# A change to a kernel

A Trainium2 kernel in raw Bass. Each change is traced through the code before it is run; then its result is given, and at the end why.

## The inputs

From the reference program:

~~~python
D_MODEL = 1024
BATCH = 1
SEQ = 512
DEPTH = 2
D_FF = 4 * D_MODEL
NORM_EPS = 1e-6
N_EVEN = (DEPTH + 1) // 2
N_ODD = DEPTH // 2
GDN_HEADS = 8
GDN_HEAD_DIM = 64
GDN_WIDTH = GDN_HEADS * GDN_HEAD_DIM
GDN_CONV = 4
GDN_CHUNK = 64
SC_WIDTH = D_MODEL - GDN_WIDTH
SC_CONV = 3
EVEN_IN = 4 * GDN_WIDTH + 2 * GDN_HEADS + 3 * SC_WIDTH
NSA_HEADS = 16
NSA_HEAD_DIM = D_MODEL // NSA_HEADS
NSA_KV_GROUPS = 4
NSA_HPG = NSA_HEADS // NSA_KV_GROUPS
NSA_KV_WIDTH = NSA_KV_GROUPS * NSA_HEAD_DIM
CMP_BLOCK = 32
CMP_STRIDE = 16
CMP_HIDDEN = 256
SEL_BLOCK = 64
N_SELECT = 16
WINDOW = 512
Q_BLOCK = 128
ODD_IN = NSA_HEADS * NSA_HEAD_DIM + 6 * NSA_KV_WIDTH + 3 * NSA_HEADS
ROPE_THETA = 500000.0
ROPE_DIM = NSA_HEAD_DIM // 4
N_HEADS = D_MODEL // 128
QK_NOPE_DIM = 64
QK_ROPE_DIM = 32
QK_HEAD_DIM = QK_NOPE_DIM + QK_ROPE_DIM
V_HEAD_DIM = 64
ATTN_WIDTH = N_HEADS * V_HEAD_DIM
Q_LORA_RANK = D_MODEL // 4
KV_LORA_RANK = D_MODEL // 4
ROPE_THETA_2 = 10000.0
N_BRANCHES = 2
def setup_inputs(seed=0):
    out = dict(first_inputs(seed))
    for name, value in second_inputs(seed + 1).items():
        if name != "x":
            out[name + "_2"] = value
    return out
def setup_inputs(seed=0):
    import zlib
    import numpy as np
    out = dict(_drawn_inputs(seed))
    spreads = {}
    factors = {'mix_norm': 4.146,
     'mlp_norm': 5.125,
     'final_norm': 5.281,
     'ev_o_norm': 8.0,
     'od_cmp_pos': 3.553,
     'norm_g_2': 4.035,
     'q_latent_g_2': 8.0,
     'kv_latent_g_2': 8.0,
     'w_uq_2': 3.502,
     'q_head_g_2': 8.0,
     'k_head_g_2': 8.0,
     'b_merge_2': 7.545}
    for name, (base, spread) in spreads.items():
        noise = np.random.default_rng([zlib.crc32(name.encode()), seed]).standard_normal(out[name].shape)
        drawn = base * np.exp(spread * noise) if base else spread * noise
        out[name] = jnp.asarray(drawn.astype(out[name].dtype))
    for name, factor in factors.items():
        out[name] = (out[name] * factor).astype(out[name].dtype)
    return out
~~~

## The kernel

This version passes the check below. Parts that the changes do not touch are left out, as marked.

~~~python
import numpy as np
from concourse import mybir
F32 = mybir.dt.float32
F32R = mybir.dt.float32r
BF16 = mybir.dt.bfloat16
ACT = mybir.ActivationFunctionType
ALU = mybir.AluOpType
AX = mybir.AxisListType.X
P = 128
T = 512
D = 1024
KT = D // P
NT = T // P
FF_PARTS = 8
RING = 3
# ... lines 16 to 20 left out
N_CMP = T // 16
# ... lines 22 to 25 left out
FK = T // 2 // P
# ... lines 27 to 42 left out
    at, out = 0, {}
# ... lines 44 to 48 left out
PHASE0, PHASE0_N = columns([("blk64", P), ("triu", P), ("notyet", P)])
PHASE1, PHASE1_N = columns([("causal", P), ("cmp_mask", NT * N_CMP), ("rot", P), ("cos", T), ("sin", T)])
PHASE2, PHASE2_N = columns([("dft_d", 2 * P), ("cos4", T), ("sin4", T), ("blk64_2", P), ("blk32_4", 4)])
# ... lines 52 to 59 left out
AB_ROWS = 40
# ... lines 61 to 75 left out
def constant_arrays():
    f4 = np.float32
    eye, i, j = np.eye(P, dtype=f4), np.arange(P)[None, :], np.arange(P)[:, None]
    common = np.concatenate([eye, np.ones((P, P), f4)], 1)
    phase0 = np.concatenate([
# ... lines 81 to 91 left out
    cos, sin, _ = rope_rows(10000.0, MLA_ROPE, 0, MLA_ROPE)
# ... lines 93 to 95 left out
    phase2 = np.concatenate([np.cos(ang) * norm, -np.sin(ang) * norm, cos, sin, (i // 64 == j // 64).astype(f4),
# ... lines 97 to 99 left out
def stream_of(inp):
    blocks = []
# ... lines 102 to 128 left out
    ab = np.zeros((D, AB_ROWS), w.dtype)
# ... lines 130 to 150 left out
    for key, half in NSA_FRONT:
# ... lines 152 to 190 left out
    def put(name, a, n=0):
        at = PARAMS[name][0] + n
        out[:a.shape[0], at:at + a.shape[1]] = a
# ... lines 194 to 252 left out
    if key[0] in ("kk1", "kk2", "qk"):
        return [(key[0], 2 * key[1] + s) for s in range(2)]
    if key[0] in ("y5", "d5"):
# ... lines 256 to 284 left out
def plan_core():
    block, bank, split, beside, early = {}, {}, {}, {}, set()
    uses, fills, turn, at = [0] * 8, [0] * 8, [0, 0], 0
# ... lines 288 to 290 left out
        take(key, b, key in early or pool == 1 and key[0] not in ("lat", "hs2", "kpe"))
    def take(key, b, announced=True):
        bank[key] = (b, uses[b], fills[b])
# ... lines 294 to 297 left out
        beside[key] = uses[b + 1]
    def gemm(keys, blocks, pool=0, apart=False):
# ... lines 300 to 302 left out
        for key in keys:
# ... lines 304 to 309 left out
        for key in keys:
# ... lines 311 to 325 left out
        key, b = ("tile", layer, part, m), at_blocks(1)
        block[key] = (b, b)
        bank[key] = (m, uses[m], fills[m])
# ... lines 329 to 362 left out
        for i, key in enumerate(keys):
# ... lines 364 to 397 left out
    for ch in range(NT):
# ... lines 399 to 419 left out
    for key, half in NSA_FRONT:
# ... lines 421 to 437 left out
        for key in keys:
# ... lines 439 to 455 left out
        for which in (1, 0):
# ... lines 457 to 489 left out
    sums = [block[key][0] + n for kind in ("up", "gate") for key in block if key[0] == kind for n in range(2)]
    return block, bank, split, beside, early, at, sums
class Core:
    pass
def place(nc, c):
    at = (nc.sbuf_base + 63) // 64 * 64
    top = nc.sbuf_usable_end
    def put(name, shape, offset, dtype=F32):
        size = (4 * int(np.prod(shape[1:])) + 31) // 32 * 32
        assert offset + size <= top, (name, offset + size - top)
        return nc.alloc_sbuf_tensor_at(name, shape, dtype, offset=offset), offset + size
    def aligned(n):
        return (n + 2048 - 1) // 2048 * 2048
    c.tiny, at = put("tiny", [P, 64], at)
# ... lines 504 to 515 stand in the diff
    at_rstd = at
# ... lines 517 to 527 stand in the diff
    c.phase2, _ = put("phase2", [P, PHASE2_N], phase)
    tail = (top - 2 * 32768) // 2048 * 2048
    h, a, local = tail, tail + 32768, at
    c.h_hi, _ = put("h_hi", [P, KT, T], h, F32R)
    c.h_lo, _ = put("h_lo", [P, KT, T], h + 16384, F32R)
    c.a_hi, _ = put("a_hi", [P, KT, T], a, F32R)
    c.a_lo, _ = put("a_lo", [P, KT, T], a + 16384, F32R)
# ... lines 535 to 543 left out
    c.qkv, o = put("qkv", [P, 12, T], local)
    c.wT, _ = put("wT", [P, 4, T], local + 4 * 2048)
    c.u, _ = put("u", [P, 4, T], local + 8 * 2048)
    c.z, o = put("z", [P, 4, T], o)
    c.Ld, _ = put("Ld", [P, GDN_H * NT, BASE], o)
    c.MT, o = put("MT", [P, 2, T], o)
    c.Ls, _ = put("Ls", [P, BASE, BASE], o)
    c.kbe, o = put("kbe", [P, NT, P], o)
    c.vtok, o = put("vtok", [P, NT, P], o)
    c.outer, _ = put("outer", [P, BASE * BASE // 4], o)
    c.Y5, o = put("Y5", [P, 8 * 32], o)
    c.Y6, o = put("Y6", [P, 8 * 64], o)
    c.inv, _ = put("inv", [P, BASE, BASE], o)
    c.invT, _ = put("invT", [P, BASE, BASE], o + 4096)
# ... lines 558 to 561 left out
    c.gc_row, _ = put("gc_row", [P, T], o)
    c.e_row, o = put("e_row", [P, T], o)
# ... lines 564 to 570 left out
    c.AT0, _ = put("AT0", [P, 4, T], a)
    c.AT1, _ = put("AT1", [P, 4, T], a + 16384)
    c.q_lo1, _ = put("q_lo1", [P, 8, T], local, F32R)
    c.q_hi1, _ = put("q_hi1", [P, 8, T], a, F32R)
    c.q, o = put("q", [P, 8, T], local)
    c.keys_lo, _ = put("keys_lo", [P, 2, 2, T], o, F32R)
# ... lines 577 to 602 left out
    c.v2, _ = put("v2", [P, NT, T], local)
    c.z_a, _ = put("z_a", [P, 4, T], o)
    c.z_f, _ = put("z_f", [P, 4, T], o + 8192)
    c.cn_hi, o = put("cn_hi", [P, 4, T], o, F32R)
    c.cn_lo, o = put("cn_lo", [P, 4, T], o, F32R)
    c.d_hi, _ = put("d_hi", [P, FK, FG, 2 * P], o, F32R)
    c.d_lo, _ = put("d_lo", [P, FK, FG, 2 * P], o + 8192, F32R)
    c.q2_r, _ = put("q2_r", [P, MLA_H, T], o, F32R)
    c.q2, o = put("q2", [P, MLA_H, T], o)
    c.k2_r, _ = put("k2_r", [P, 4, T], o, F32R)
    c.k2, o = put("k2", [P, 4, T], o)
    c.k2_pe_r, _ = put("k2_pe_r", [P, 2, T], o, F32R)
    c.k2_pe, o = put("k2_pe", [P, 2, T], o)
    c.k_hi, _ = put("k_hi", [P, 4, T], a, F32R)
    c.q_hi, _ = put("q_hi", [P, 4, T], a + 16384, F32R)
    odd = [put(f"u_odd_{i}", [P, 2, T // 2], o + 2048 * i)[0] for i in range(2)]
    o += 4096
    c.head_t, _ = put("head_t", [P, 2, T], a + 16384)
# ... lines 621 to 625 left out
    c.probT2, _ = put("probT2", [P, 2, 2, T], a + 8192)
    c.kpe, _ = put("kpe", [P, T], a + 8192 + 4096)
    c.k_root, _ = put("k_root", [P, 4, T], a)
    c.kn = [far[:, 0, :], far[:, 1, :], c.probT2[:, 0, 0, :], c.probT2[:, 0, 1, :]]
    assert o <= tail, o - tail
    place_gates(c, put, local, at_rstd, a)
    c.u_f, _ = put("u_f", [P, 4, T], a + 16384 + 8192)
def place_gates(c, put, local, at_rstd, a):
    far = local + 57344
    c.t2_hi, _ = put("t2_hi", [P, PAIRS, 4, HALF], local, F32R)
    low, o = put("t2_lo", [P, 3, 4, HALF], local + 40960, F32R)
    low_far, _ = put("t2_lo_far", [P, 1, 4, HALF], far, F32R)
# ... lines 638 to 645 left out
    at = [at_rstd, at_rstd + 2048, local + 53248, local + 55296, at_rstd + 4096, at_rstd + 6144, far + 4096]
# ... lines 647 to 653 left out
def add_semaphores(nc, ctx, c):
    def sem(name):
        return ctx.enter_context(nc.semaphore(name))
# ... lines 657 to 660 left out
    c.common_loaded = sem("common_loaded")
    c.params_loaded = sem("params_loaded")
    c.params_rest = sem("params_rest")
    c.phase0_loaded = sem("phase0_loaded")
    c.phase1_loaded = sem("phase1_loaded")
    c.phase2_loaded = sem("phase2_loaded")
# ... lines 667 to 680 left out
    c.split_hi = sem("split_hi")
    c.split_lo = sem("split_lo")
    c.vector_step = sem("vector_step")
# ... lines 684 to 689 stand in the diff
    c.rstd_ready = sem("rstd_ready")
    c.final_ready = sem("final_ready")
    c.gain_ready = sem("gain_ready")
# ... lines 693 to 697 left out
    c.g_ln_ready = sem("g_ln_ready")
# ... lines 699 to 746 left out
def prob_count(n, s, b):
    full, rest = divmod(n, len(NSA_STEPS))
    widths = [2 * len(brs) for _, brs in NSA_STEPS]
    return full * sum(widths) + sum(widths[:rest]) + s * len(NSA_ITEMS[n][2]) + b + 1
def program_tensor(pe, nc, c, block, bank, split, beside, early, sum_blocks):
    mm = nc.tensor.matmul
    ident, ones = c.common[:, 0:P], c.common[:, P:2 * P]
    sums = [0]
    def claim(key):
        b, n, _ = bank[key]
        if n:
            pe.wait_ge(c.bank_read[b], n)
        return c.psum[b]
    def claim_pair(key):
        b, n, _ = bank[key]
        if n:
            pe.wait_ge(c.bank_read[b], n)
        if beside[key]:
            pe.wait_ge(c.bank_read[b + 1], beside[key])
# ... lines 766 to 769 left out
        b, n, _ = bank[key]
        pe.wait_ge(c.bank_read[b], n + 1)
    def three(out, w_hi, w_lo, x_hi, x_lo, first, last):
        mm(out, w_hi, x_lo, start=first, stop=False)
        mm(out, w_lo, x_hi, start=False, stop=False)
        return mm(out, w_hi, x_hi, start=False, stop=last)
    def gemm(key, x_hi, x_lo, tile0=0, needs=None, cols=T, view=None, beside=None, width=P):
        out = claim(key)[0:width, 0:cols]
        if view:
            out = view(out)
        for k in range(len(x_hi)):
# ... lines 781 to 790 left out
            elif key in early and k == len(x_hi) - 1:
                ins.then_inc(fill(key), 1)
            if beside:
                beside(k)
    def token_major(keys, x_hi, x_lo, n_in, needs=None, beside=None):
        outs = [claim(key) for key in keys]
        first, last = block[keys[0]]
        for k in range(n_in):
# ... lines 799 to 807 left out
                            k == 0, k == n_in - 1)
            if half:
# ... lines 810 to 815 stand in the diff
            i = sums[0]
            pe.wait_ge(c.sq_ready, i + 1)
            mm(out[0:rows, :], over, c.sq[0:rows, i % 2, :], start=k == 0, stop=k == n - 1).then_inc(c.sq_used, 1)
            sums[0] += 1
    def norm_sum(n):
        i = NORMS.index(n)
        out = claim(("ssq", n))
        read(("squares", n))
        mm(out[:, :], ones, c.norm[:, i % 2, :], start=True, stop=True).then_inc(fill(("ssq", n)), 1)
# ... lines 825 to 830 left out
    def seven(key, half, t_hi, t_lo, w_sums, free=None, ready=None):
# ... lines 832 to 835 left out
        for n, (_, w, x) in enumerate(SEVEN):
# ... lines 837 to 899 left out
    k0 = {n: c.phase0[:, a:a + w] for n, (a, w) in PHASE0.items()}
# ... lines 901 to 946 left out
        for s, ch, n in blocks_of:
# ... lines 948 to 958 left out
        for s, ch, n in blocks_of:
# ... lines 960 to 970 left out
        for s, ch, n in blocks_of:
            ins = mm(out[high, 64 * n:64 * n + 64], c.MT[low, s, ch * P + 64:ch * P + P], c.X[low, n, :], start=True, stop=True)
        ins.then_inc(fill(("y6", p)), 1)
    def inverse_128_out(p):
        out = claim(("d6", p))
        read(("y6", p))
        read(("d5", p, 1))
        for s, ch, n in blocks_of:
# ... lines 979 to 981 left out
    def solved_values(p):
        out = claim(("u", p))
        read(("d6", p))
        read(("vt", p))
        for s, ch, n in blocks_of:
            ins = mm(out[:, 64 * n:64 * n + 64], c.XT[:, s, chunks[ch]], c.vtok[:, ch, pair[s]], start=True, stop=True)
        ins.then_inc(fill(("u", p)), 1)
    def solved_keys(p):
        out = claim(("w", p))
        read(("kt", p))
        for s, ch, n in blocks_of:
            ins = mm(out[pair[s], chunks[ch]], c.kbe[:, ch, pair[s]], c.XT[:, s, chunks[ch]], start=True, stop=True)
        ins.then_inc(fill(("w", p)), 1)
    def beside_tile(t):
# ... lines 996 to 1002 stand in the diff
                    turned(key, {"kt": 4, "vt": 8}[key[0]] + key[1])
                elif key[0] == "y5":
# ... lines 1005 to 1016 left out
                    gates(key)
        return run
    for t, tile in enumerate(GDN_TILES):
# ... lines 1020 to 1027 stand in the diff
        out = c.psum[bank[("o", ch)][0]]
        for h in range(GDN_H):
            p, s = h // 2, h % 2
# ... lines 1031 to 1034 left out
    def step_state(ch):
        out = claim(("ds", ch))
# ... lines 1037 to 1046 left out
    claim(("o", 0))
# ... lines 1048 to 1050 left out
    for ch in range(1, NT):
# ... lines 1052 to 1055 left out
        out = claim(("ws", ch))
        for p in range(4):
            ins = mm(out[:, p * P:p * P + P], c.wT[:, p, t], c.S[:, p, :], start=True, stop=True)
        ins.then_inc(fill(("ws", ch)), 1)
        out = claim(("o", ch))
        if ch == 1:
            pe.wait_ge(c.q_decayed, 4)
        for p in range(4):
            mm(out[:, p * P:p * P + P], c.S[:, p, :], c.qkv[:, p, t], start=p == 0, stop=False, skip_group_check=True)
        sum_squares(("on", ch - 1), k0["blk64"])
        short_half(ch)
        read(("ws", ch))
        if ch < NT - 1:
            step_state(ch)
        step_out(ch)
    short_half(NT)
    sum_squares(("on", NT - 1), k0["blk64"])
    for m in range(NT + 1, KT):
        short_half(m)
    def solved(k):
        pe.wait_ge(c.split_lo, split[("ya", NT - 1)] + 1)
    for m in range(KT):
        gemm(("out", 0, m), a_hi[0:4], a_lo[0:4], tile0=4 * (m % 2), needs=solved if m == 0 else None)
# ... lines 1079 to 1081 left out
    def block_hidden(key, half):
        n, kv, b = 5 * N_CMP, key[1], block[key][half]
        out = c.psum[bank[key][0]] if half else claim(key)
# ... lines 1085 to 1098 left out
    for key, half in NSA_FRONT:
# ... lines 1100 to 1215 left out
    k2 = {n: c.phase2[:, a:a + w] for n, (a, w) in PHASE2.items()}
    for l in range(LAYERS2):
        for name, n in (("ckv", 2), ("cq", 2), ("kpe", 1), ("uf", 4)):
            for i in range(n):
                gemm((name, l, i), h_hi, h_lo, needs=parted("h", 4 + l) if name == "ckv" and i == 0 else None)
                if name == "ckv" and i == 0:
                    norm_sum(5 if l else "final")
                if l == 0 and name == "cq" and i == 1:
# ... lines 1224 to 1230 stand in the diff
        mm(out[:, :], ones[rope_rows_in, :], c.sq[rope_rows_in, sums[0] % 2, :], start=True, stop=True).then_inc(c.sq_used, 1)
        sums[0] += 1
        cn_hi, cn_lo = tiles(c.cn_hi, 4), tiles(c.cn_lo, 4)
        for i in range(4):
# ... lines 1235 to 1244 stand in the diff
                q_sums.append(claim(("hs2", l, "q"))[:, 0:NT * MLA_H].rearrange("p (n h) -> p n h", n=NT))
            for i in range(first, last):
                at = sums[0]
                pe.wait_ge(c.sq_ready, at + 1)
                over, h0, n = (k2["blk32_4"], 4 * i, 4) if i < 2 else (k2["blk64_2"][:, 0:P:64], 2 * (i - 2), 2)
                for qt in range(NT):
                    ins = mm(q_sums[0][:, qt, h0:h0 + n], c.sq[:, at % 2, qt * P:qt * P + P], over, start=i == qt == 0, stop=i == 5 and qt == NT - 1,
                             skip_group_check=True)
                ins.then_inc(c.sq_used, 1)
                sums[0] += 1
        b = block[("v2", l, 0)][0]
        pe.wait_ge(c.w_lo_ready, b + 1)
        for tt in range(NT):
            out, t = claim(("v2", l, tt)), slice(tt * P, tt * P + P)
# ... lines 1259 to 1264 left out
        def scores(quad):
# ... lines 1266 to 1270 left out
            for i in range(2):
                outs.append(claim_pair(keys[i]))
# ... lines 1273 to 1340 left out
        for k in range(FK):
            pe.wait_ge(c.w_lo_ready, first + k + 1)
            slot, last = (first + k) % RING, k == FK - 1
# ... lines 1344 to 1378 left out
    key = {1: ("out", 0, k), 2: ("down", 0, FF_PARTS - 1, k), 3: ("out", 1, k), "final": ("down", 1, FF_PARTS - 1, k),
           5: ("out2", 0, k)}[n]
    b, use, _ = bank[key]
# ... lines 1382 to 1388 left out
    return row.rearrange("p (h c) -> p h c", h=8)
def block_positions(pa):
# ... lines 1391 to 1397 stand in the diff
    eps = pa["eps"]
    count = {"w": 0, "w21": 0, "s_hi": 0, "sq": 0, "used": 0, "rstd": 0, "step": 0, "norm_sq": 0}
    reader = [None, None]
    def weights(upto):
        while count["w"] <= min(upto, n_blocks - 1):
            b = count["w"]
# ... lines 1404 to 1407 left out
            if b in sums:
# ... lines 1409 to 1411 left out
            if b in sums:
                end = 4 * SUM_BLOCK if sums.index(b) % 2 else 3 * SUM_BLOCK
                cols, to = slice(SUM_BLOCK, end), slice(SUM_BLOCK - PAIR_SHIFT, end - PAIR_SHIFT)
                ins = f(c.w_hi[:, b % RING, to], c.raw[:, b % RING, cols], ACT.Copy)
                cols = slice(end, n)
            if cols.start < n:
                ins = f(c.w_hi[:, b % RING, cols], c.raw[:, b % RING, cols], ACT.Copy)
            ins.then_inc(c.w_hi_ready, 1)
            count["w"] += 1
    def w21(b):
# ... lines 1422 to 1428 left out
        if i < UP_SUMS and i % (UP_SUMS // 2) == 0:
            for n in SUM_BANKS:
                act.wait_ge(c.bank_read[n], beside[("mlp", i // (UP_SUMS // 2), n)])
        elif i >= UP_SUMS and (i - UP_SUMS) % (2 * len(GATE_PAIRS)) == 0:
            act.wait_ge(c.split_lo, split[("t2", (i - UP_SUMS) // (2 * len(GATE_PAIRS)), PAIRS - 1)] + 1)
        f(c.psum[SUM_BANKS[0]][:, 0:SUM_BLOCK], c.raw[:, b % RING, 0:SUM_BLOCK], ACT.Copy).then_inc(c.w21_ready, 1)
    def sums_hi(b):
# ... lines 1436 to 1440 left out
        if i > 1:
            act.wait_ge(c.block_used, sums[i - 2] + 1)
        f(sum_slots(c, i)[0][:, i % 2, :], c.pairs[SUM_BANKS[0] // 2][:, :, :].rearrange("p b t -> p (b t)"), ACT.Copy).then_inc(c.s_hi_ready, 1)
    def product(key):
        weights(block[key][1] + 2)
        if key in early:
# ... lines 1447 to 1450 left out
        b, _, n = bank[key]
# ... lines 1452 to 1454 left out
        b, n, _ = bank[key]
# ... lines 1456 to 1458 left out
    def step(ins):
        ins.then_inc(c.scalar_step, 1)
        count["step"] += 1
        act.wait_ge(c.scalar_step, count["step"])
    def square_buffer(i, sem, value):
        if reader[i % 2]:
            act.wait_ge(*reader[i % 2])
        reader[i % 2] = (sem, value)
        return c.sq[:, i % 2, :]
# ... lines 1468 to 1473 stand in the diff
        act.wait_ge(c.sq_used, count["used"])
        f(dst, c.psum[bank[key][0]][0:rows, :], ACT.Ln, bias=eps[0:rows, :], scale=1.0 / width).then_inc(release(key), 1)
    def rstds(keys, width, n=1):
        outs = [c.rstd[:, (count["rstd"] + i) % 2, :] for i in range(len(keys))]
        for key, out in zip(keys, outs):
            log_mean(out, key, width, n)
        for key, out in zip(keys, outs):
            read(key)
            f(out, out, ACT.Exp, scale=-0.5).then_inc(c.rstd_ready, 1)
        count["rstd"] += len(keys)
    def hi(key, dst, after=None):
        if after:
            read(after)
        elif key in source:
            act.wait_ge(c.split_src, source[key] + 1)
        f(dst, c.stage[:, split[key] % 3, :], ACT.Copy).then_inc(c.split_hi, 1)
    def norm_square(n, k):
# ... lines 1491 to 1503 left out
        f(dst[:, :], c.x[:, k, :], ACT.Square).then_inc(c.norm_sq, 1)
    def norm_hi(n, k):
        f(c.h_hi[:, k, :], c.x[:, k, :], ACT.Copy, scale=norm_gain(c, pa, n, k)).then_inc(c.split_hi, 1)
# ... lines 1507 to 1511 left out
    def norm_root(n):
        out = c.norm[:, NORMS.index(n) % 2, :]
        f(out, filled(("ssq", n))[:, :], ACT.Ln, bias=eps, scale=1.0 / D).then_inc(release(("ssq", n)), 1)
# ... lines 1515 to 1526 left out
    def mlp(layer):
        norm_n = 2 * layer + 1
        tile, first_pair = [block[("tile", layer, *key)][0] for key in FIRST_TILES], block[("up", layer, *UP_PAIRS[0])][0]
        def gained(i):
            if i:
                act.wait_ge(c.split_lo, split[("t", norm_n, i - 1)] + 1)
            else:
                for b in INPUT_BANKS:
                    act.wait_ge(c.bank_read[b], beside[("mlp", layer, b)])
            f(c.psum[INPUT_BANKS[0]][:, :], c.x[:, 2 * i, :], ACT.Copy, scale=norm_gain(c, pa, norm_n, 2 * i)).then_inc(c.gained, 1)
        def input_sums_hi(i):
            act.wait_ge(c.t_ready, layer * PAIRS + i + 1)
            f(c.t_hi[:, i, :, :].rearrange("p b t -> p (b t)"),
              c.pairs[INPUT_BANKS[0] // 2][:, :, :].rearrange("p b t -> p (b t)"), ACT.Copy).then_inc(c.split_hi, 1)
        def squared(part, m, b):
# ... lines 1542 to 1544 left out
            f(y[:, :], y[:, :], ACT.Square).then_inc(c.split_hi, 1)
# ... lines 1546 to 1572 left out
        for n, (part, g) in enumerate(UP_PAIRS):
# ... lines 1574 to 1581 left out
            f(c.first[:, n % 2, :], filled((*key, 0))[:, 0:HALF], ACT.Copy).then_inc(c.first_ready, 1)
# ... lines 1583 to 1593 left out
    ab = slice(0, AB_ROWS)
    f(c.tiny[ab, 0:1], pa["a_log"][ab, :], ACT.Exp)
# ... lines 1596 to 1600 left out
    weights(1)
    for k in range(KT):
        if k == 3:
# ... lines 1604 to 1609 stand in the diff
    act.wait_ge(c.g_e_ready, 1)
    step(f(c.e_row[ab, :], c.e_row[ab, :], ACT.Exp, scale=-1.0))
    f(c.e_row[ab, :], c.e_row[ab, :], ACT.Ln, bias=c.common[ab, P:P + 1]).then_inc(c.g_ln_ready, 1)
    def head_roots(*tiles):
        outs = [c.psum[bank[("l2", i)][0]][:, :] for i in tiles]
        for out in outs:
            count["used"] += 1
            act.wait_ge(c.sq_used, count["used"])
            ins = f(out, out, ACT.Ln, bias=eps, scale=1.0)
        step(ins)
        for out in outs:
# ... lines 1621 to 1627 stand in the diff
                if key[0] == "gcr":
                    read(key)
                    act.dma_start(c.row_dram[0:GDN_H, :], c.gc_row[0:GDN_H, :]).then_inc(c.row_saved, 16)
                elif key[0] == "vt":
                    f(c.vtok[:, :, :].rearrange("p n d -> p (n d)"), filled(key)[:, :], ACT.Copy).then_inc(release(key), 1)
                elif key[0] == "y5":
                    for a in range(2):
                        odd, part = slice(64 * a + 32, 64 * a + 64), (*key, a)
                        f(c.Y5[odd, :], filled(part)[odd, 0:256], ACT.Copy, scale=-1.0).then_inc(release(part), 1)
                elif key[0] == "d5":
                    part = (*key, 1)
                    f(c.XT[64:96, :, :].rearrange("p s (n e) -> p (s n) e", n=NT)[:, :, 96:128],
                      filled(part)[64:96, 0:256].rearrange("p (n e) -> p n e", n=8), ACT.Copy).then_inc(release(part), 1)
                elif key[0] == "y6":
                    f(c.Y6[64:P, :], filled(key)[64:P, :], ACT.Copy, scale=-1.0).then_inc(release(key), 1)
                elif key[0] == "w":
                    f(c.wT[:, key[1], :], filled(key)[:, :], ACT.Copy).then_inc(release(key), 1)
# ... lines 1645 to 1671 left out
    for t, tile in enumerate(GDN_TILES):
# ... lines 1673 to 1676 left out
        for n in SILU_AT.get(t, ()):
            act.wait_ge(c.conv_ready, n + 1)
            key = GDN_TILES[n]
            f(c.qkv[:, key[1], :], c.psum[bank[key][0]][:, :], ACT.Silu).then_inc(release(key), 1)
# ... lines 1681 to 1727 left out
    def step_hi(ch):
        key, cols = ("ya", ch), slice(ch * P, ch * P + P)
        read(("o", ch))
        f(c.a_hi[:, 0:4, cols], c.stage[:, split[key] % 3, :].rearrange("p (a i) -> p a i", a=4), ACT.Copy).then_inc(c.split_hi, 1)
# ... lines 1732 to 1737 left out
    for ch in range(1, NT):
# ... lines 1739 to 1755 left out
    for kv in range(2):
        f(by_phase(c.kc_hi[:, kv, 4, :])[:, :, 0:2], block_positions(pa), ACT.Copy).then_inc(c.kc_hi_ready, 1)
# ... lines 1758 to 1770 left out
        key, rows = rope_tiles[i]
# ... lines 1772 to 1778 left out
    def score_hi(kind, n):
        act.wait_ge(c.rope_out[2 if kind == "keys" else n // 2], 16 * 4)
        src, dst = [nsa_part(t, n) for t in ((c.keys, c.keys_hi) if kind == "keys" else (c.q, c.q_hi1))]
        f(dst, src, ACT.Copy).then_inc(c.score_hi, 1)
    for kv in range(2):
        for m in range(2):
# ... lines 1785 to 1787 left out
            dst, src = c.hid_k[:, m, :], out[:, 0:P]
            if kv:
                dst = c.hid_v[:, m, :].rearrange("p (g n c) -> p g n c", g=4, n=4)
                src = src.rearrange("p (g c) -> p g c", g=4).unsqueeze(2).to_broadcast([P, 4, 4, N_CMP])
            f(dst, src, ACT.Silu, bias=c.tiny[:, 8 + i:9 + i]).then_inc(release(key), 1)
# ... lines 1793 to 1795 left out
    key = ("kcb",)
    act.wait_ge(c.kcb_clear, 1)
    for s in range(2):
        rows = slice(64 * s, 64 * s + 64)
        src = filled(key)[rows, 0:P].rearrange("p (n s c) -> p n s c", s=2, c=N_CMP)[:, :, s]
# ... lines 1801 to 1803 left out
    f(c.vcb[:, :, :].rearrange("p g d -> p (g d)"), filled(("vcb",))[:, 0:4 * NSA_D], ACT.Copy).then_inc(release(("vcb",)), 1)
# ... lines 1805 to 1808 left out
        key = ("pcT", qt)
# ... lines 1810 to 1841 left out
    for tt in (2, 3):
        f(c.v[:, tt, :], c.psum[bank[("v", tt)][0]][:, :], ACT.Copy, scale=c.tiny[:, 20 + tt:21 + tt]).then_inc(release(("v", tt)), 1)
    for i in range(len(NSA_ITEMS) + 3):
        if 2 <= i < len(NSA_ITEMS) + 2:
# ... lines 1846 to 1848 left out
            f(c.probT[:, n % 4, :, 0:end], c.pairs[bank[key][0] // 2][:, :, 0:end], ACT.Copy).then_inc(release(key), 1)
# ... lines 1850 to 1860 left out
        if i >= 4 and (i - 4) % len(NSA_STEPS) == NSA_LAST:
            j = (i - 4) // len(NSA_STEPS)
            act.wait_ge(c.attn_out, j + 1)
            f(c.a_hi[:, j, :], c.psum[bank[("o1", j)][0]][:, :], ACT.Copy).then_inc(c.attn_hi, 1)
    act.wait_ge(c.attn_out, 8)
    f(c.a_hi[:, 7, :], c.psum[bank[("o1", 7)][0]][:, :], ACT.Copy).then_inc(c.attn_hi, 1)
    act.dma_start(c.phase2[:, :], c.in_phase2).then_inc(c.phase2_loaded, 16)
# ... lines 1868 to 1870 left out
    for l in range(LAYERS2):
# ... lines 1872 to 1883 left out
            passed("cq", l, i)
        passed("kpe", l, 0)
# ... lines 1886 to 1892 stand in the diff
        i, rope_part = count["sq"], slice(MLA_NOPE, MLA_QK)
        f(square_buffer(i, c.sq_used, i + 1)[rope_part, :], c.kpe[rope_part, :], ACT.Square).then_inc(c.sq_ready, 1)
        count["sq"] += 1
        passed("uf", l, 3)
# ... lines 1897 to 1908 stand in the diff
        count["used"] += 5
        for i in range(4):
            act.wait_ge(c.k_sum_ready, l * 4 + i + 1)
            key = ("hs2", l, "k", i)
            f(c.k_root[:, i, :], c.psum[bank[key][0]][:, :], ACT.Ln, bias=eps, scale=1.0 / MLA_QK).then_inc(release(key), 1)
        def value_out(tt):
            key = ("v2", l, tt)
            f(c.v2[:, tt, :], (filled if key in early else product)(key)[:, :], ACT.Copy).then_inc(release(key), 1)
# ... lines 1917 to 1919 left out
        for i in range(4):
            read(("hs2", l, "k", i))
# ... lines 1922 to 1924 left out
        def key_hi(i):
            act.wait_ge(c.heads_full, 6 * l + 3 + i)
            f(c.k_hi[:, i, :], c.k2[:, i, :], ACT.Copy).then_inc(c.heads_hi, 1)
            if i % 2:
                f(rope_keys_hi(c, l)[i // 2], c.k2_pe[:, i // 2, :], ACT.Copy).then_inc(c.heads_hi, 1)
        for i in range(2):
            act.wait_ge(c.heads_full, 6 * l + 1 + i)
            f(c.q2_r[:, 2 + i, :], c.q2[:, i, :], ACT.Copy).then_inc(c.heads_hi, 1)
        for i in range(4, MLA_H):
            read(("uq", l, i - 2))
            square(c.q2[:, i, :])
            f(c.q_hi[:, i - 4, :], c.q2[:, i, :], ACT.Copy).then_inc(c.heads_hi, 1)
# ... lines 1937 to 1940 left out
        key, q_root = ("hs2", l, "q"), c.q_root[:, :, :].rearrange("p n h -> p (n h)")
        count["used"] += 6
        act.wait_ge(c.sq_used, count["used"])
        f(q_root, c.psum[bank[key][0]][:, 0:NT * MLA_H], ACT.Ln, bias=pa["eps_qk"]).then_inc(release(key), 1)
# ... lines 1945 to 1959 left out
        def turned_back(n):
# ... lines 1961 to 1965 left out
            f(c.probT2[:, n % 2, 1, :], out[:, 1, :], ACT.Copy).then_inc(release(key), 1)
# ... lines 1967 to 1985 left out
        for k in range(FK):
            for g in range(FG):
                f(c.d_hi[:, k, g, :], filled(("dd", l, g, k))[:, 0:2 * P], ACT.Copy).then_inc(c.d_hi_ready, 1)
        def inputs(i):
            banks = GATE_INPUT_BANKS[i]
            if i < 2:
                for b in banks:
                    act.wait_ge(c.bank_read[b], beside[("gates", l, b)])
            else:
                act.wait_ge(c.split_lo, split[("t2", l, i - 2)] + 1)
            f(c.psum[banks[1]][:, HALF:T], c.h_hi[:, 2 * i, HALF:T].bitcast(F32), ACT.Copy).then_inc(c.gained, 1)
        def inputs_hi(i):
            act.wait_ge(c.t_ready, 2 * PAIRS + l * PAIRS + i + 1)
            f(c.t2_hi[:, i, :, :].rearrange("p b t -> p (b t)"),
              c.pairs[GATE_INPUT_BANKS[i][0] // 2][:, :, :].rearrange("p b t -> p (b t)"), ACT.Copy).then_inc(c.split_hi, 1)
        def gate(branch, m):
            at, sig = (l * 2 + branch) * KT + m, c.stage[:, m % 2, :] if branch else c.gated[m]
            f(sig, sig, ACT.Sigmoid, bias=pa["merge"][:, at:at + 1]).then_inc(c.sig_ready, 1)
        def merged_hi(m):
            act.wait_ge(c.merged, l * KT + m + 1)
            f(c.m_hi[m], c.psum[bank[("y", l, 1, m)][0]][:, :], ACT.Copy).then_inc(c.split_hi, 1)
# ... lines 2007 to 2036 left out
        for n, (branch, p) in enumerate(GATE_PAIRS):
# ... lines 2038 to 2048 left out
            f(c.first_g[:, n % 2, :], filled((*key, 0))[:, 0:HALF], ACT.Copy).then_inc(c.first_ready, 1)
# ... lines 2050 to 2065 left out
def program_vector(dve, nc, c, block, bank, split, early, sums):
# ... lines 2067 to 2070 left out
    ident = c.common[:, 0:P]
    count = {"step": 0, "rstd": 0, "norm_sq": 0, "norm_sum": 0}
    def product(key):
        if key in early:
# ... lines 2075 to 2078 left out
        b, _, n = bank[key]
# ... lines 2080 to 2082 left out
        b, n, _ = bank[key]
# ... lines 2084 to 2086 left out
    def step(ins):
        ins.then_inc(c.vector_step, 1)
        count["step"] += 1
        dve.wait_ge(c.vector_step, count["step"])
# ... lines 2091 to 2094 left out
    def stage(key, writes=True):
# ... lines 2096 to 2142 left out
    def weight_sums(b):
        i, slot = sums.index(b), b % RING
# ... lines 2145 to 2260 left out
    ab = slice(0, AB_ROWS)
    x_row, e_row = c.ab_row[ab, :], c.e_row[ab, :]
    key = ("ab",)
# ... lines 2264 to 2270 left out
        key, u = ("qkv", i), c.sc[:, n % 2, :]
# ... lines 2272 to 2360 left out
        key, y = ("l2", i), c.qkv[:, i, :]
# ... lines 2362 to 2391 left out
        if tile[0] == "qkv":
# ... lines 2393 to 2425 left out
        o, key = c.psum[bank[("o", ch)][0]], ("ya", ch)
# ... lines 2427 to 2432 left out
        key, cols = ("ya", ch), slice(ch * P, ch * P + P)
# ... lines 2434 to 2437 left out
    for ch in range(NT):
# ... lines 2439 to 2474 left out
    key = ("gl_gates",)
# ... lines 2476 to 2498 left out
    for key, half in NSA_FRONT:
# ... lines 2500 to 2537 left out
        key, b, y = ("rope", i), 2 * (i % 2), c.rope_x[:, i, :]
# ... lines 2539 to 2558 left out
    for i, (kind, n) in enumerate(NSA_PARTS):
        dve.wait_ge(c.score_hi, i + 1)
        src, hi_part, lo_part = [nsa_part(t, n) for t in ((c.keys, c.keys_hi, c.keys_lo) if kind == "keys" else (c.q, c.q_hi1, c.q_lo1))]
# ... lines 2562 to 2602 left out
    k2 = {n: c.phase2[:, a:a + w] for n, (a, w) in PHASE2.items()}
    for l in range(LAYERS2):
# ... lines 2605 to 2612 left out
        pe_rows, swapped, key, k_gain = slice(MLA_NOPE, MLA_QK), slice(MLA_QK, P), ("kpe", l, 0), pa["k_head"][:, l:l + 1]
# ... lines 2614 to 2648 left out
        rope_sum, key = c.norm[:, 1 - NORMS.index(4 + l) % 2, :], ("hs2", l, "rope")
# ... lines 2650 to 2757 left out
        def gate_rooted(branch, m, key, out=None):
# ... lines 2759 to 2770 left out
        def merged_lo(m):
            dve.wait_ge(c.split_hi, split[("m", l, m)] + 1)
            tt_op(c.m_lo[m], c.psum[bank[("y", l, 1, m)][0]][:, :], c.m_hi[m].bitcast(F32), ALU.subtract).then_inc(c.split_lo, 1)
# ... lines 2774 to 2835 left out
def build(nc, in_x, in_weights, in_common, in_phase0, in_phase1, in_phase2, in_params, out):
    from contextlib import ExitStack
    block, bank, split, beside, early, n_blocks, sums = plan_core()
    assert in_weights.shape[0] == n_blocks, (in_weights.shape, n_blocks)
    ctx = ExitStack()
    with ctx:
# ... lines 2842 to 2850 left out
        blocks = ctx.enter_context(nc.Block())
        @blocks.sync
        def _(sp):
            for i in range(KT // 2):
                if i == 1:
                    sp.dma_start(c.raw[:, 0, 0:TILES * AB_ROWS], in_weights[0][:, 0:TILES * AB_ROWS]).then_inc(c.raw_loaded[0], 16)
                sp.dma_start(c.x[:, 2 * i:2 * i + 2, :], in_x[2 * i * P:2 * (i + 1) * P, :].rearrange("(k p) t -> p k t", p=P))\
                    .then_inc(c.x_loaded[i], 16)
            for b in range(1, RING):
                sp.dma_start(c.raw[:, b, :], in_weights[b]).then_inc(c.raw_loaded[b], 16)
            sp.dma_start(c.common[:, :], c.in_common).then_inc(c.common_loaded, 16)
            sp.dma_start(c.params[:, PARAMS_FIRST:], c.in_params[:, PARAMS_FIRST:]).then_inc(c.params_rest, 16)
            sp.dma_start(c.phase0[:, :], c.in_phase0).then_inc(c.phase0_loaded, 16)
            for b in range(RING, n_blocks):
                sp.wait_ge(c.w_lo_ready, b - RING + 1)
                sp.dma_start(c.raw[:, b % RING, :], in_weights[b]).then_inc(c.raw_loaded[b % RING], 16)
            for m in range(KT):
                bnk, use, _ = bank[("out2", LAYERS2 - 1, m)]
# ... lines 2869 to 2881 stand in the diff
                    end = 4 * SUM_BLOCK if sums.index(b) % 2 else 3 * SUM_BLOCK
                    ins = low_part(b % RING, SUM_BLOCK, end, PAIR_SHIFT)
# ... lines 2884 to 2892 stand in the diff
        @blocks.tensor
        def _(pe):
            program_tensor(pe, nc, c, block, bank, split, beside, early, sums)
def kernel(**inputs):
# ... lines 2897 to 2899 left out
    common, phase0, phase1, phase2 = constant_arrays()
    arrays = {
        "in_x": np.ascontiguousarray(inp["x"][0].T), "in_weights": stream_of(inp), "in_common": common, "in_phase0": phase0,
        "in_phase1": phase1, "in_phase2": phase2, "in_params": parameter_array(inp),
# ... lines 2904 to 2910 left out
~~~

## The check

Each version is built for the chip and then run in the instruction-level simulator with its race detector on. The run must end, and the outputs must be finite and agree with the reference within bounds. A version can fail by a data race, a semaphore race, a deadlock, NaN or inf, wrong values, a read of memory that it has not written, or a refusal by the build. The simulator fills memory that was never written with NaN and refuses most reads of bytes that still belong to an earlier tile. The race detector takes semaphore waits and drains, with what follows from them, as order. Queue order serves between TensorE's matmuls and transposes, except in the row-tile case below; on another engine it does not order a compute instruction's write after an earlier compute instruction's read, whatever the distance. It also counts as data races, when nothing orders them, two engines on one PSUM bank and 32-partition quadrant, reads included; two matmuls from different row tiles of one tiling mode into one bank and quadrant; and two Pool instructions in which different Q7 cores both read or both write the same 16 partitions, the cores being counted from each operand's start partition. A wait on an engine's compute instruction covers its earlier compute instructions. Most reads of SBUF or PSUM bytes last written under another tensor's name are refused, padding included.

## Change 1, to the kernel above

~~~diff
--- before.py
+++ after.py
@@ -504,12 +504,14 @@
     c.q_root, at = put("q_root", [P, NT, MLA_H], at)
     c.nb2, at = put("nb2", [P, 3, 8], at)
     c.egl, at = put("egl", [P, NT, 4], at)
+    c.ones_r, _ = put("ones_r", [P, P], at + 4 * P, F32R)
     c.common, at = put("common", [P, COMMON_N], at)
     at = aligned(at)
     c.x, at = put("x", [P, KT, T], at)
     c.raw, at = put("raw", [P, RING, TILES * P], at)
     c.w_hi, at = put("w_hi", [P, RING, TILES * P], at, F32R)
     c.w_lo, at = put("w_lo", [P, RING, TILES * P], at, F32R)
+    c_stage = at
     c.stage, at = put("stage", [P, 3, T], at)
     c.norm_r, _ = put("norm_r", [P, 2, T], at, F32R)
     c.norm, at = put("norm", [P, 2, T], at)
@@ -517,11 +519,15 @@
     c.XT, _ = put("XT", [P, 2, T], at)
     c.rope_x, _ = put("rope_x", [P, 3, T], at)
     c.rstd, at = put("rstd", [P, 2, T], at)
+    c.sq_hi, _ = put("sq_hi", [P, 2, T], c_stage, F32R)
+    c.sq_lo, _ = put("sq_lo", [P, 2, T], at, F32R)
     c.sq, at = put("sq", [P, 2, T], at)
     c.params, at = put("params", [P, PARAMS_N], at)
     at = (at + 63) // 64 * 64
     phase = at
     at = aligned(at + 4 * max(PHASE_N, PHASE0_N + 2 * T))
+    c.blk64_r, _ = put("blk64_r", [P, P], phase + 4 * PHASE0["blk64"][0], F32R)
+    c.blk64_2_r, _ = put("blk64_2_r", [P, P], phase + 4 * PHASE2["blk64_2"][0], F32R)
     c.phase0, _ = put("phase0", [P, PHASE0_N], phase)
     c.eg, _ = put("eg", [P, 2, T], phase + 4 * PHASE0_N)
     c.phase1, _ = put("phase1", [P, PHASE1_N], phase)
@@ -684,6 +690,8 @@
     c.scalar_step = sem("scalar_step")
     c.sq_ready = sem("sq_ready")
     c.sq_used = sem("sq_used")
+    c.sq_lo_ready = sem("sq_lo_ready")
+    c.masks_rounded = sem("masks_rounded")
     c.norm_sq = sem("norm_sq")
     c.norm_sum = sem("norm_sum")
     c.norm_ready = sem("norm_ready")
@@ -810,6 +818,16 @@
                 ins.then_inc(c.block_used, 1)
             if beside:
                 beside(k)
+    rounded_sums = [0]
+    def sum_rounded(key, over, n=1):
+        out = claim(key)
+        for k in range(n):
+            slot = sums[0] % 2
+            pe.wait_ge(c.sq_lo_ready, rounded_sums[0] + 1)
+            mm(out[:, :], over, c.sq_hi[:, slot, :], start=k == 0, stop=False)
+            mm(out[:, :], over, c.sq_lo[:, slot, :], start=False, stop=k == n - 1).then_inc(c.sq_used, 1)
+            sums[0] += 1
+            rounded_sums[0] += 1
     def sum_squares(key, over, n=1, rows=P):
         out = claim(key)
         for k in range(n):
@@ -996,7 +1014,7 @@
         def run(k):
             for key in BESIDE.get((t, k), ()):
                 if key[0] == "l2":
-                    sum_squares(key, k0["blk64"])
+                    sum_rounded(key, c.blk64_r[:, :])
                 elif key[0] in ("kk1", "kk2", "qk"):
                     grams(*key)
                 elif key[0] in ("kt", "vt"):
@@ -1020,8 +1038,10 @@
         gemm(tile, h_hi, h_lo, beside=beside_tile(t))
         if t == 0:
             pe.wait_ge(c.common_loaded, 16)
+            pe.wait_ge(c.masks_rounded, 1)
             norm_sum(0)
             pe.wait_ge(c.phase0_loaded, 16)
+            pe.wait_ge(c.masks_rounded, 2)
     def short_half(m):
         gemm(("outb", m), a_hi[4:8], a_lo[4:8], tile0=4 * (m % 2), needs=parted("yb") if m == 0 else None)
     def step_out(ch):
@@ -1224,7 +1244,7 @@
                     norm_sum(4)
                 if name == "uf" and i == 1:
                     for which in (1, 0):
-                        sum_squares(("lat", l, which), ones, 2)
+                        sum_rounded(("lat", l, which), c.ones_r[:, :], 2)
         rope_rows_in = slice(MLA_NOPE, MLA_QK)
         out = claim(("hs2", l, "rope"))
         pe.wait_ge(c.sq_ready, sums[0] + 1)
@@ -1235,10 +1255,11 @@
             gemm(("kn", l, i), cn_hi[2:4], cn_lo[2:4], tile0=2 * i, needs=parted("cn", l, first=2) if i == 0 else None)
         if l == 0:
             pe.wait_ge(c.phase2_loaded, 16)
+            pe.wait_ge(c.masks_rounded, 3)
         for h in range(6):
             gemm(("uq", l, h), cn_hi[0:2], cn_lo[0:2], tile0=2 * h if h < 4 else 2 * h - 4, needs=parted("cn", l) if h == 0 else None)
             if 2 <= h < 6:
-                sum_squares(("hs2", l, "k", h - 2), k2["blk64_2"])
+                sum_rounded(("hs2", l, "k", h - 2), c.blk64_2_r[:, :])
         q_sums = []
         def query_sums(first, last):
             if not q_sums:
@@ -1391,7 +1412,7 @@
     return pa["cmp_pos"].rearrange("p (c h) -> p h c", c=2)
 def source_numbers(split):
     return {key: n for n, key in enumerate(k for k in split if k[0] == "cn")}
-def program_scalar(act, nc, c, block, bank, split, beside, early, n_blocks, sums):
+def program_scalar(act, nc, c, block, bank, split, beside, early, n_blocks, sums, squares_behind):
     f = nc.scalar.activation
     source = source_numbers(split)
     pa = {n: c.params[:, a:a + w] for n, (a, w) in PARAMS.items()}
@@ -1468,6 +1489,12 @@
     def square(src, rows=P):
         i = count["sq"]
         f(square_buffer(i, c.sq_used, i + 1)[0:rows, :], src, ACT.Square).then_inc(c.sq_ready, 1)
+        count["sq"] += 1
+    def square_parts(src):
+        i = count["sq"]
+        f(square_buffer(i, c.sq_used, i + 1), src, ACT.Square)
+        f(c.sq_hi[:, i % 2, :], src, ACT.Square).then_inc(c.sq_ready, 1)
+        squares_behind.append((count["w"], i))
         count["sq"] += 1
     def log_mean(dst, key, width, n=1, rows=P):
         count["used"] += n
@@ -1604,6 +1631,10 @@
             weights(2)
         norm_square(0, k)
     weights(3)
+    act.wait_ge(c.common_loaded, 16)
+    f(c.ones_r[:, :], c.common[:, P:2 * P], ACT.Copy).then_inc(c.masks_rounded, 1)
+    act.wait_ge(c.phase0_loaded, 16)
+    f(c.blk64_r[:, :], c.phase0[:, PHASE0["blk64"][0]:PHASE0["blk64"][0] + P], ACT.Copy).then_inc(c.masks_rounded, 1)
     norm_root(0)
     act.wait_ge(c.params_rest, 16)
     weights(4)
@@ -1621,7 +1652,7 @@
             f(out, out, ACT.Exp, scale=-0.5).then_inc(c.l2_root, 1)
     def head_square(i):
         read(("qkv", i))
-        square(c.qkv[:, i, :])
+        square_parts(c.qkv[:, i, :])
     def beside_tile(t):
         for k in range(KT):
             for key in BESIDE.get((t, k), ()):
@@ -1886,7 +1917,7 @@
         passed("uf", l, 1)
         for i in LATENTS:
             read((("cq", "ckv")[i // 2], l, i % 2))
-            square(c.c[:, i, :])
+            square_parts(c.c[:, i, :])
         passed("uf", l, 2)
         rstds([("lat", l, 1), ("lat", l, 0)], 2 * P, 2)
         act.wait_ge(c.kpe_ready, l + 1)
@@ -1897,12 +1928,15 @@
         for i in LATENTS:
             hi(("cn", l, i), c.cn_hi[:, i, :])
         passed("kn", l, 3)
+        if l == 0:
+            act.wait_ge(c.phase2_loaded, 16)
+            f(c.blk64_2_r[:, :], c.phase2[:, PHASE2["blk64_2"][0]:PHASE2["blk64_2"][0] + P], ACT.Copy).then_inc(c.masks_rounded, 1)
         for i in range(6):
             key = ("uq", l, i)
             f(c.q2[:, i if i < 2 else i + 2, :], product(key)[:, :], ACT.Copy).then_inc(release(key), 1)
             if 1 <= i < 5:
                 read(("kn", l, i - 1))
-                square(c.kn[i - 1])
+                square_parts(c.kn[i - 1])
         for i in range(2):
             read(("uq", l, i))
             square(c.q2[:, i, :])
@@ -2869,13 +2903,24 @@
                 sp.wait_ge(c.bank_read[bnk], use + 1)
                 sp.dma_start(out[m * P:m * P + P, :], c.x[:, m, :]).then_inc(c.out_written, 16)
             sp.wait_ge(c.out_written, 16 * KT)
+        squares_behind = []
+        @blocks.scalar
+        def _(act):
+            program_scalar(act, nc, c, block, bank, split, beside, early, n_blocks, sums, squares_behind)
         @blocks.gpsimd
         def _(pool):
             def low_part(slot, first, end, shift):
                 to = slice(first - shift, end - shift)
                 return nc.gpsimd.tensor_tensor(c.w_lo[:, slot, to], c.raw[:, slot, first:end],
                                                c.w_hi[:, slot, to].bitcast(F32), ALU.subtract)
+            def square_low(i):
+                pool.wait_ge(c.sq_ready, i + 1)
+                nc.gpsimd.tensor_tensor(c.sq_lo[:, i % 2, :], c.sq[:, i % 2, :], c.sq_hi[:, i % 2, :].bitcast(F32), ALU.subtract)\
+                    .then_inc(c.sq_lo_ready, 1)
             for b in range(n_blocks):
+                for behind, i in squares_behind:
+                    if behind == b:
+                        square_low(i)
                 pool.wait_ge(c.w_hi_ready, b + 1)
                 n, end = TILES * (P if b else AB_ROWS), 0
                 if b in sums:
@@ -2884,9 +2929,6 @@
                 if end < n:
                     ins = low_part(b % RING, end, n, 0)
                 ins.then_inc(c.w_lo_ready, 1)
-        @blocks.scalar
-        def _(act):
-            program_scalar(act, nc, c, block, bank, split, beside, early, n_blocks, sums)
         @blocks.vector
         def _(dve):
             program_vector(dve, nc, c, block, bank, split, early, sums)
~~~

### Trace

1. The diff, hunk by hunk.
- `place`: `ones_r` (F32R, [128,128]) at `common` + 512 bytes. `sq_hi` at the start of `stage`, covering slots 0 and 1. `sq_lo` at the offset of `sq`. `blk64_r` and `blk64_2_r` over those columns of `phase0` and `phase2`.
- Semaphores `sq_lo_ready` and `masks_rounded`.
- Tensor: `sum_rounded` makes two matmuls per square. It replaces `sum_squares` for `l2`, `lat` and `hs2 k`. Waits on `masks_rounded` 1, 2, 3.
- Scalar: `square_parts` writes `sq` and `sq_hi` and appends `(count["w"], i)` to `squares_behind`. Three in-place rounding copies of masks.
- Pool: `square_low` before block `behind`. The scalar block moves ahead of gpsimd.

2. Does the Pool find a filled `squares_behind`? The list is filled by `program_scalar`, and the scalar block now stands before gpsimd, so the entries exist when the Pool loop is written. Engine streams are separate, so the move changes no wait.

3. Can the Pool's new wait lock? An entry `(w, i)` is placed before block w, after blocks 0 to w-1. ACT emitted the `w_hi` copies of 0 to w-1 before the square and block w after it. The Pool waits `sq_ready >= i + 1`, and the square depends on products whose blocks ACT has already rounded. Both engines thus keep the same relative order. For example, an entry with w = 6 has the Pool finish block 5, then the square, then block 6. No cycle shows here.

4. Is `sq_ready >= i + 1` the right count? `square`, `square_parts` and the explicit `kpe` square each add 1 and raise `count["sq"]` by 1. In `square_parts` the first ACTIVATE carries no increment and the second does; a wait on the second covers the earlier one. The count holds.

5. Slot reuse: `square_buffer(i, c.sq_used, i + 1)` makes square i+2 wait until the tensor engine has used square i. `sq_used` comes from the `sq_lo` matmul, which follows the `sq_hi` one. The Pool's in-place write precedes that matmul through `sq_lo_ready`. So ACT's later write of `sq` and `sq_hi` comes after all readers. The tensor engine's `sums[0]` and `rounded_sums[0]` both rise per trip, and the explicit `kpe` sum raises only `sums[0]`; slot parity follows `sums[0]`, as ACT's follows `count["sq"]`.

6. Operands: the subtraction on Pool reads and writes SBUF only, which is legal, since the Trainium skill's PSUM page bars GpSimd only from PSUM. `sq_lo = sq - sq_hi` is element for element over the same bytes, on the same partitions. Matmul operands are F32R on both sides.

7. Is `stage` free while `sq_hi` occupies slots 0 and 1? For `lat`, the `cn` staging needs `rstd`, which needs all the `lat` sums, so the staging follows. For `kn`, ACT's `read(("kn", ...))` comes after a tensor wait on `parted("cn", ...)`, so those stage reads should be finished. For `l2`, the vector lines that use `stage` during the GDN tiles are left out, so nothing can be said of them.

8. Now the masks. ACT waits `common_loaded >= 16` and runs `f(c.ones_r[:, :], c.common[:, P:2 * P], ACT.Copy).then_inc(c.masks_rounded, 1)`. `common` is [ident 128 | ones 128], so its ones start at column 128, byte 512. `ones_r` is placed at `at + 4 * P` = the base + 512, with 512 bytes per partition. It covers exactly `common[:, P:2P]`. The copy's own read is of bytes written by the DMA under `common`; that is allowed. Afterwards those bytes were last written under `ones_r`.

9. Who still reads them under `common`? `program_tensor` keeps `ident, ones = c.common[:, 0:P], c.common[:, P:2 * P]`; the diff does not touch that line. `norm_sum` keeps `mm(out[:, :], ones, c.norm[:, i % 2, :], start=True, stop=True)`. At t == 0 the tensor engine runs `pe.wait_ge(c.common_loaded, 16)`, then `pe.wait_ge(c.masks_rounded, 1)`, then `norm_sum(0)`. The wait guarantees that the copy into `ones_r` has ended before the read. So the matmul always reads bytes under `common` that were last written under `ones_r`. Most reads of bytes last written under another tensor's name are refused, this matmul's among them, and equal values (1.0 survives rounding) do not alter that.

10. Might this alias be treated as the same tensor, as with `.bitcast(F32)` elsewhere? `bitcast` is a view of the tensor itself; `ones_r` is a separate `alloc_sbuf_tensor_at` with its own name. The older aliases fit this reading: `q2_r[:, 2 + i]` is written in slots 2 and 3, which ACT's copies into `q2` skip (`i if i < 2 else i + 2`). The `sq`/`sq_lo` pair is also sound: `sq` is rewritten by ACT before each later read as `sq`.

11. The same fault repeats. ACT's `bias=c.common[ab, P:P + 1]` reads column 128 of `common`, after the copy in its stream. `sum_squares(("on", ch - 1), k0["blk64"])` reads `phase0` columns last written as `blk64_r`. The rope sum uses `ones[rope_rows_in, :]`, and `query_sums` uses `k2["blk64_2"][:, 0:P:64]` after `blk64_2_r`.

12. Does anything fail before `norm_sum(0)`? Before it stand the gemms of `ab` and of tile 0, with no new operand, and the mask copies, whose sources are loaded by DMAs that sync issues in its prologue. ACT needs only `weights(3)` beforehand, and sync issues block 3 after all of those DMAs. The tensor wait for `masks_rounded` 1 is met with no dependence on `norm_sum(0)`, since `norm_root(0)` comes after the copies. No lock precedes it.

13. Weighing: the synchronisation of the new squares holds in the printed lines; a clash on `stage` during `l2` is only possible, and later. The read of `ones` under `common` after `ones_r` was written is certain on every schedule and comes at the first norm sum. The forecast is a refused read of bytes that belong to another tensor.

Verdict before the run: it reads memory that it has not written, or goes out of bounds (chance of passing: 6 in 100).

### Result

The version read memory that it had not written, or went out of bounds.

~~~text
RuntimeError: Attempt to read data for sbuf tensor common_54 (id: 11) accessed memory that's potentially conflicting with
  - ones_r_53 (line 500, 
~~~

## Trying a fix

Step 9 found it: `common_54` (id 11) is `common`, and `ones_r_53` owns its ones columns. Line 500 is `put`'s `return nc.alloc_sbuf_tensor_at(...)`; the message is cut after it. Step 11's other readers need the owning names too.

~~~diff
--- before.py
+++ after.py
@@ -759,5 +759,5 @@
 def program_tensor(pe, nc, c, block, bank, split, beside, early, sum_blocks):
     mm = nc.tensor.matmul
-    ident, ones = c.common[:, 0:P], c.common[:, P:2 * P]
+    ident, ones = c.common[:, 0:P], c.ones_r[:, :].bitcast(F32)
     sums = [0]
     def claim(key):
@@ -990,4 +990,5 @@
             ins = mm(out[high, 64 * n:64 * n + 64], c.MT[low, s, ch * P + 64:ch * P + P], c.X[low, n, :], start=True, stop=True)
         ins.then_inc(fill(("y6", p)), 1)
+    k0["blk64"] = c.blk64_r[:, :].bitcast(F32)
     def inverse_128_out(p):
         out = claim(("d6", p))
@@ -1235,4 +1236,5 @@
     mlp(1)
     k2 = {n: c.phase2[:, a:a + w] for n, (a, w) in PHASE2.items()}
+    k2["blk64_2"] = c.blk64_2_r[:, :].bitcast(F32)
     for l in range(LAYERS2):
         for name, n in (("ckv", 2), ("cq", 2), ("kpe", 1), ("uf", 4)):
@@ -1641,5 +1643,5 @@
     act.wait_ge(c.g_e_ready, 1)
     step(f(c.e_row[ab, :], c.e_row[ab, :], ACT.Exp, scale=-1.0))
-    f(c.e_row[ab, :], c.e_row[ab, :], ACT.Ln, bias=c.common[ab, P:P + 1]).then_inc(c.g_ln_ready, 1)
+    f(c.e_row[ab, :], c.e_row[ab, :], ACT.Ln, bias=c.ones_r[ab, 0:1].bitcast(F32)).then_inc(c.g_ln_ready, 1)
     def head_roots(*tiles):
         outs = [c.psum[bank[("l2", i)][0]][:, :] for i in tiles]
~~~

Every printed reader of the three masks after rounding now names the tensor that wrote them, the renamed ones as a float32 view of unchanged ones and zeros. The `masks_rounded` waits order the tensor engine's reads, and the `step` before `ACT.Ln` orders the bias read. No space or count changes. Left-out readers of these columns, or a clash between `sq_hi` and `stage` during the `l2` squares, remain possible; a pass is somewhat likelier than not. Chance of passing: 62 in 100.

The patched version passed the check.

The run confirms that the renamed reads satisfy the check and that no other fault follows under it; the patched version was not run on a chip. The patch quiets the check: addresses, values and order stay as they were, and only the names of the reads change. It gives up no overlap and no part of the change. The hunks for `blk64`, `blk64_2` and the `bias` were not tested alone.

## Why change 1 failed

The deciding rule comes from the stated check: most reads of bytes last written under another tensor's name are refused, even where address and value agree. Before the change nothing was written over the ones in `common` under a second name, so the same `norm_sum` line was safe. A chip would not be harmed by the naming: the printed wait orders the matmul after the copy, and the bytes read are the same.

The trace in hindsight. The forecast was right. Step 9 decided it, by following `ones` from its unchanged binding to the read that `masks_rounded` 1 forces after the copy; step 8 supplied the exact overlap. Step 11's further sites are all changed in the patched version. Step 12 is false in "ACT needs only `weights(3)` beforehand": the code also puts eight `norm_square(0, k)` calls before the mask copies, and their body is partly left out. Step 7's `l2` doubt rested on left-out vector lines; the patched version keeps `sq_hi` over `stage` unchanged and passes, which settles that doubt for the check. It also settles steps 3 and 5, whose Pool wait and slot reuse are unchanged.

To carry over. When a change rewrites bytes of one tensor under a second tensor's name, search for every later read of those bytes under the first name that no write under the first name precedes, including slices bound to local variables and activation `bias` operands.
